# Transformer block: four parallel mixers, merge gates, FFN, gated embedding, norm

A Trainium2 kernel in Tile, and a series of changes to it. Each change is traced through the code, then its result is given.

The kernel keeps most activations with channels on partitions, and splits most fp32 operands into high and low float32r parts so that a product takes three matmuls. A first RMS norm feeds projections for a short convolution, masked attention, a spatial gating unit and a 31-tap convolution with layer norm; `conv_tap` runs the taps on VectorE, and each 31-tap accumulator `cacc` is first written in `conf_gate`. Per-branch sigmoid gates merge the four results, then an output projection, a chunked FFN, a gated embedding projection and a final norm follow. Most large SBUF tiles share tagged slots in `gp`, whose counts stand in `SLOTS`; PSUM is split into two double-bank "g" slots, one double-bank "s" slot and two single-bank "a" slots. Tile derives all semaphores from tile accesses and gives each tile a slot at its first write.

## The inputs

The reference program's inputs, by name, type and shape:

~~~text
x: float32 [1, 1024, 1024]
p: float32 [1, 1, 1024, 256]
g_mix: float32 [1, 1024]
w_in: float32 [1, 1024, 2560]
conv_a: float32 [1, 3, 256]
sgu_ln_g: float32 [1, 256]
sgu_ln_b: float32 [1, 256]
sgu_w: float32 [1, 4, 128, 128]
sgu_b: float32 [1, 4, 128]
conf_dw: float32 [1, 31, 256]
conf_ln_g: float32 [1, 256]
conf_ln_b: float32 [1, 256]
w_branch: float32 [1, 4, 256, 1024]
w_merge_gate: float32 [1, 4, 1024, 1024]
w_out: float32 [1, 1024, 1024]
g_ffn: float32 [1, 1024]
w_ffn_in: float32 [1, 1024, 5632]
w_ffn_out: float32 [1, 2816, 1024]
g_ple: float32 [1, 1024]
w_ple_gate: float32 [1, 1024, 1024]
w_ple_proj: float32 [1, 256, 1024]
g_final: float32 [1024]
~~~

## The kernel

This version passes the check below.

~~~python
import math
from contextlib import ExitStack
import concourse.bass as bass
import concourse.tile as tile
from concourse import mybir
from concourse._compat import with_exitstack
F32 = mybir.dt.float32
F32R = mybir.dt.float32r
AF = mybir.ActivationFunctionType
ALU = mybir.AluOpType
P = 128
S = 1024
D = 1024
KD = D // P
NB = S // P
HID = 2816
NJ = HID // P
CA = 3
CK = 31
EPS = 1e-6
NEG = 3.0e38
CHUNKS = (2, 4, 4, 4, 4, 4)
V_GMIX, V_GFFN, V_GPLE, V_GFIN = 0, 8, 16, 24
V_CA = 32
V_CK = V_CA + 2 * CA
V_LNG = V_CK + 2 * CK
V_LNB = V_LNG + 2
V_END = V_LNB + 2
@with_exitstack
def mixers_kernel(ctx, tc, xT, pT, vec, mask, sgu_ln, sgu_wT, sgu_b, w_in, w_tok, w_gate, w_br, w_out,
                  w_fi, w_fo, w_pg, w_pp, outT):
    nc = tc.nc
    const = ctx.enter_context(tc.tile_pool(name="const", bufs=1))
    xp = ctx.enter_context(tc.tile_pool(name="xp", bufs=16))
    wp = ctx.enter_context(tc.tile_pool(name="wp", bufs=2))
    gp = ctx.enter_context(tc.tile_pool(name="gp", bufs=1))
    sm = ctx.enter_context(tc.tile_pool(name="sm", bufs=4))
    psg = ctx.enter_context(tc.tile_pool(name="psg", bufs=2, space=bass.MemoryType.PSUM))
    psa = ctx.enter_context(tc.tile_pool(name="psa", bufs=2, space=bass.MemoryType.PSUM))
    SLOTS = {"T": 4, "sg": 2, "at": 5, "vt": 2, "mk": 1, "sc": 1, "Y0": 4, "YA": 4, "YC": 4, "Y2": 4, "rs": 1}
    BIG = ("at",) * 5 + ("vt",) * 2 + ("sc",)
    def T(name, dt=F32, w=S, tag="T"):
        return gp.tile([P, w], dt, tag=tag, name=name, padded_shape=[P, S], bufs=SLOTS[tag])
    def M(name, k):
        return T(name, tag=BIG[k])
    turn = {"n": 0, "cycle": ("g", "g", "s")}
    def G(name):
        tag = turn["cycle"][turn["n"] % len(turn["cycle"])]
        turn["n"] += 1
        return psg.tile([P, S], F32, tag=tag, name=name, bufs=2 if tag == "g" else 1)
    def A(name):
        return psa.tile([P, 512], F32, tag="a", name=name)
    vs = const.tile([P, V_END], F32, name="vs")
    nc.sync.dma_start(vs, vec)
    epst = const.tile([P, 1], F32, name="epst")
    nc.vector.memset(epst, EPS)
    onesf = const.tile([P, P], F32, name="onesf")
    nc.vector.memset(onesf, 1.0)
    onesr = const.tile([P, P], F32R, name="onesr")
    nc.vector.tensor_copy(onesr, onesf)
    ident = const.tile([P, P], F32, name="ident")
    nc.gpsimd.affine_select(ident, onesf, pattern=[[-1, P]], compare_op=ALU.is_equal, fill=0.0,
                            base=0, channel_multiplier=1)
    def load_w(name, ap, n=S):
        out = []
        piece = min(n, 512)
        for c in range(0, n, piece):
            raw = wp.tile([P, piece], F32, tag=f"wr{piece}", name=f"{name}r{c}", bufs=2 if piece == 256 else 3)
            nc.sync.dma_start(raw, ap[:, c:c + piece] if len(ap.shape) == 2 else ap)
            hi = wp.tile([P, piece], F32R, tag=f"wh{piece}", name=f"{name}h{c}", bufs=2 if piece == 256 else 3)
            lo = wp.tile([P, piece], F32R, tag=f"wl{piece}", name=f"{name}l{c}", bufs=2 if piece == 256 else 3)
            nc.scalar.copy(hi, raw)
            nc.vector.tensor_sub(lo, raw, hi.bitcast(F32))
            out += [(hi[:, j:j + P], lo[:, j:j + P]) for j in range(0, piece, P)]
        return out
    def mm_k(ps, w, act, first, last, cols=(0, 512)):
        wh, wl = w
        ah, al = act
        n = 512
        for c in cols:
            nc.tensor.matmul(ps[:, c:c + n], wh, ah[:, c:c + n], start=first, stop=False)
        for c in cols:
            nc.tensor.matmul(ps[:, c:c + n], wh, al[:, c:c + n], start=False, stop=False)
        for c in cols:
            nc.tensor.matmul(ps[:, c:c + n], wl, ah[:, c:c + n], start=False, stop=last)
    def gemm(ps, w, acts):
        n = len(acts)
        for k in range(n):
            mm_k(ps, w[k], acts[k], k == 0, k == n - 1)
    class Norm:
        def __init__(self, name, gcol, alloc):
            self.name, self.gcol, self.parts, self.sums, self.alloc = name, gcol, [], [], alloc
        def add(self, k, x):
            g = vs[:, self.gcol + k:self.gcol + k + 1]
            hi, lo = self.alloc(f"{self.name}h{k}", k), self.alloc(f"{self.name}l{k}", k)
            nc.scalar.activation(hi, x, AF.Copy, scale=g)
            nc.vector.scalar_tensor_tensor(lo, x, g, hi.bitcast(F32), ALU.mult, ALU.subtract)
            self.parts.append((hi, lo))
            sq = T(f"{self.name}sq{k}")
            nc.scalar.activation(sq, x, AF.Square)
            if k == 0:
                self.sums = [sq]
            elif k < KD - 1:
                nc.vector.tensor_add(self.sums[0], self.sums[0], sq)
            else:
                self.sums.append(sq)
        def rstd(self):
            return rsqrt_sum(self.name, self.sums, 1.0 / D, tag="rs")[0]
    def rsqrt_sum(name, sums, scale, w=S, tag="T"):
        nb = w // P
        ps = A(name + "ss")
        for b in range(nb):
            for i, t in enumerate(sums):
                nc.tensor.matmul(ps[:, b:b + 1], t[:, b * P:(b + 1) * P], onesf[:, 0:1], start=(i == 0),
                                 stop=(i == len(sums) - 1))
        sr = sm.tile([P, nb], F32, tag="sr", name=name + "sr", bufs=2, padded_shape=[P, NB])
        nc.scalar.activation(sr, ps[:, :nb], AF.Sqrt, bias=epst, scale=scale)
        nc.vector.reciprocal(sr, sr)
        dg = T(name + "dg", F32, w)
        nc.vector.tensor_mul(dg.rearrange("p (b c) -> p b c", c=P), ident.unsqueeze(1).to_broadcast([P, nb, P]),
                             sr.unsqueeze(2).to_broadcast([P, nb, P]))
        r = T(name + "r", F32, w, tag)
        for c in range(0, w, 512):
            n = min(512, w - c)
            ps = A(name + f"ps{c}")
            for j in range(0, n, P):
                nc.tensor.matmul(ps[:, j:j + P], onesf, dg[:, c + j:c + j + P], start=True, stop=True)
            nc.scalar.copy(r[:, c:c + n], ps[:, :n])
        return r, sr
    def X(name, k=0):
        return xp.tile([P, S], F32R, tag="x", name=name)
    def Y(name, k):
        return T(name, F32R, S, ("Y0", "YA", "YC", "Y2")[k // 2])
    first = (18, 16, 6)
    ps1 = {i: G(f"pj{i}") for i in first}
    w1 = {}
    for n, i in enumerate(first):
        w1[i] = [T(f"w1{hl}{i}", F32R, S, "Y0" if n < 2 else "YA") for hl in "hl"]
    n1 = Norm("n1", V_GMIX, X)
    for k in range(KD):
        xt = M(f"x{k}", k)
        nc.sync.dma_start(xt, xT[k * P:(k + 1) * P, :])
        if k % 4 == 0:
            for i in first:
                raw = wp.tile([P, 512], F32, tag="wr512", name=f"w1r{i}{k}", bufs=3)
                nc.sync.dma_start(raw, w_in[i, :, k * P:k * P + 512])
                hi, lo = (t[:, k * P:k * P + 512] for t in w1[i])
                nc.scalar.copy(hi, raw)
                nc.vector.tensor_sub(lo, raw, hi.bitcast(F32))
        n1.add(k, xt)
        for i in first:
            mm_k(ps1[i], [t[:, k * P:(k + 1) * P] for t in w1[i]], n1.parts[k], k == 0, k == KD - 1)
    acts = n1.parts
    turn["cycle"] = ("g",)
    maskt = T("maskt", tag="mk")
    nc.sync.dma_start(maskt, mask)
    def proj_tile(i):
        if i in ps1:
            return ps1[i]
        w = load_w(f"wi{i}", w_in[i])
        ps = G(f"pj{i}")
        gemm(ps, w, acts)
        return ps
    rs, rtok = rsqrt_sum("n1", n1.sums, 1.0 / D, tag="rs")
    rt = sm.tile([P, NB], F32, tag="rt", name="rt", bufs=1)
    nc.vector.tensor_copy(rt, rtok)
    def proj_tok(name, w_t, outs):
        for half in range(2):
            ps = [G(f"{name}{half}{j}") for j in range(2)]
            for c in range(4):
                raw = wp.tile([P, 512], F32, tag="wr512", name=f"{name}r{half}{c}", bufs=3)
                nc.sync.dma_start(raw, w_t[:, c * 512:(c + 1) * 512])
                hi = wp.tile([P, 512], F32R, tag="wh512", name=f"{name}h{half}{c}", bufs=3)
                lo = wp.tile([P, 512], F32R, tag="wl512", name=f"{name}l{half}{c}", bufs=3)
                nc.scalar.copy(hi, raw)
                nc.vector.tensor_sub(lo, raw, hi.bitcast(F32))
                for kk in range(2):
                    k = 2 * c + kk
                    wh, wl = hi[:, kk * 256:(kk + 1) * 256], lo[:, kk * 256:(kk + 1) * 256]
                    for j in range(4):
                        o = ps[j // 2][:, (j % 2) * 512:(j % 2) * 512 + 256]
                        b = half * 4 + j
                        ah, al = (t[:, b * P:(b + 1) * P] for t in acts[k])
                        nc.tensor.matmul(o, ah, wh, start=(k == 0), stop=False)
                        nc.tensor.matmul(o, ah, wl, start=False, stop=False)
                        nc.tensor.matmul(o, al, wh, start=False, stop=(k == KD - 1))
            for j in range(4):
                b = half * 4 + j
                nc.vector.tensor_scalar(outs[b], ps[j // 2][:, (j % 2) * 512:(j % 2) * 512 + 256], rt[:, b:b + 1],
                                        None, ALU.mult)
    def conv_tap(acc, y, col, taps, j):
        wj = vs[:, col + j:col + j + 1]
        d = taps - 1 - j
        if d == 0:
            nc.vector.tensor_scalar(acc, y, wj, None, ALU.mult)
        else:
            nc.vector.scalar_tensor_tensor(acc[:, d:], y[:, :S - d], wj, acc[:, d:], ALU.mult, ALU.add)
    cv, cy = [], []
    def conf_gate(ct):
        ps = proj_tile(18 + ct)
        sg = T(f"cg{ct}")
        nc.vector.tensor_mul(sg, ps, rs)
        nc.scalar.activation(sg, sg, AF.Sigmoid)
        ps = proj_tile(16 + ct)
        y = T(f"cy{ct}", tag="YC")
        nc.vector.tensor_mul(y, ps, rs)
        nc.vector.tensor_mul(y, y, sg)
        cy.append(y)
        acc = T(f"cacc{ct}", tag="YC")
        conv_tap(acc, y, V_CK + ct * CK, CK, CK - 1)
        cv.append(acc)
    vtok = [T(f"vt{i}", tag="vt") for i in range(2)]
    def qk(ct):
        qs, kd = [], []
        kl = None
        for nm, i in (("q", 6 + ct), ("k", 8 + ct)):
            ps = proj_tile(i)
            t = T(f"{nm}{ct}")
            if nm == "q":
                nc.vector.scalar_tensor_tensor(t, ps, -(64.0 ** -0.5), rs, ALU.mult, ALU.mult)
                for h in range(2):
                    a, b = slice(h * 64, h * 64 + 64), slice(64 - h * 64, 128 - h * 64)
                    d = T(f"qs{ct}{h}", F32R, S, "at")
                    nc.scalar.copy(d[a, :], t[a, :])
                    nc.vector.tensor_sub(d[b, :], t[a, :], d[a, :].bitcast(F32))
                    qs.append(d)
            else:
                nc.vector.tensor_mul(t, ps, rs)
                kl = T(f"kl{ct}", F32R, S, "at")
                for h in range(2):
                    a, b = slice(h * 64, h * 64 + 64), slice(64 - h * 64, 128 - h * 64)
                    d = T(f"kd{ct}{h}", F32R, S, "at")
                    nc.scalar.copy(d[a, :], t[a, :])
                    nc.scalar.copy(d[b, :], t[a, :])
                    nc.vector.tensor_sub(kl[a, :], t[a, :], d[a, :].bitcast(F32))
                    kd.append(d)
        return qs, kd, kl
    yb = [[T(f"yb{ct}{hl}", F32R, S, "Y0") for hl in "hl"] for ct in range(2)]
    prs = [T(f"pr{i}", tag="Y2") for i in range(2)]
    pts = [T(f"pt{i}", tag="Y2") for i in range(2)]
    def attend(ct, qs, kd, kl):
        for b in range(NB):
            L = (b + 1) * P
            osb = sm.tile([P, P], F32, tag="osb", name=f"osb{ct}{b}", bufs=2)
            for h in range(2):
                a = slice(h * 64, h * 64 + 64)
                sc = psg.tile([P, S], F32, tag="s", name=f"sc{ct}{b}{h}", bufs=1)
                q = qs[h][:, b * P:(b + 1) * P]
                for c in range(0, L, 512):
                    n = min(512, L - c)
                    nc.tensor.matmul(sc[:, c:c + n], q, kd[h][:, c:c + n], start=True, stop=False)
                    nc.tensor.matmul(sc[:, c:c + n], q[a, :], kl[a, c:c + n], start=False, stop=True)
                pr, pt = prs[h], pts[h]
                nm = sm.tile([P, 1], F32, tag="nm", name=f"nm{ct}{b}{h}")
                ls = sm.tile([P, 1], F32, tag="ls", name=f"ls{ct}{b}{h}")
                nc.vector.tensor_tensor_reduce(out=pr[:, :L], in0=sc[:, :L], in1=maskt[:, S - L:], scale=1.0,
                                               scalar=NEG, op0=ALU.add, op1=ALU.min, accum_out=nm)
                nc.scalar.activation(pr[:, :L], pr[:, :L], AF.Exp, bias=nm, scale=-1.0, accum_out=ls)
                rl = sm.tile([P, 1], F32, tag="rl", name=f"rl{ct}{b}{h}")
                nc.vector.reciprocal(rl, ls)
                for c in range(0, L, 512):
                    n = min(512, L - c)
                    pa = A(f"ptp{ct}{b}{h}{c}")
                    for j in range(n // P):
                        nc.tensor.transpose(pa[:, j * P:(j + 1) * P], pr[:, c + j * P:c + (j + 1) * P], ident)
                    nc.scalar.copy(pt[:, c:c + n], pa[:, :n])
                po = A(f"po{ct}{b}{h}")
                hc = ct * P + h * 64
                for j in range(b + 1):
                    nc.tensor.matmul(po[:, :64], pt[:, j * P:(j + 1) * P],
                                     vtok[j // 4][:, (j % 4) * 256 + hc:(j % 4) * 256 + hc + 64],
                                     start=(j == 0), stop=(j == b))
                nc.vector.tensor_scalar(osb[:, h * 64:(h + 1) * 64], po[:, :64], rl, None, ALU.mult)
            pa = A(f"oT{ct}{b}")
            nc.tensor.transpose(pa[:, :P], osb, ident)
            hi, lo = (t[:, b * P:(b + 1) * P] for t in yb[ct])
            nc.scalar.copy(hi, pa[:, :P])
            nc.vector.tensor_sub(lo, pa[:, :P], hi.bitcast(F32))
    conf_gate(0)
    at0 = qk(0)
    proj_tok("vp", w_tok[0], [vtok[b // 4][:, (b % 4) * 256:(b % 4 + 1) * 256] for b in range(NB)])
    conf_gate(1)
    attend(0, *at0)
    attend(1, *qk(1))
    def parts(name, t, tag):
        if tag == "X":
            hi, lo = X(name + "h"), X(name + "l")
        else:
            hi, lo = T(name + "h", F32R, S, tag), T(name + "l", F32R, S, tag)
        nc.scalar.copy(hi, t)
        nc.vector.tensor_sub(lo, t, hi.bitcast(F32))
        return hi, lo
    ya = []
    for ct in range(2):
        ps = proj_tile(2 + ct)
        ac = T(f"ac{ct}")
        nc.vector.tensor_mul(ac, ps, rs)
        ps = proj_tile(4 + ct)
        ax = T(f"ax{ct}")
        nc.vector.tensor_mul(ax, ps, rs)
        nc.vector.tensor_mul(ax, ax, ac)
        for j in reversed(range(CA)):
            conv_tap(ac, ax, V_CA + ct * CA, CA, j)
        ps = proj_tile(ct)
        nc.vector.tensor_mul(ax, ps, rs)
        nc.vector.tensor_mul(ax, ax, ac)
        ya.append(parts(f"ya{ct}", ax, "YA"))
    lnb = sm.tile([P, 2, 256], F32, tag="lnb", name="lnb", bufs=1)
    nc.sync.dma_start(lnb, sgu_ln.partition_broadcast(P))
    sgc = T("sgc", F32, 6 * P, "sc").rearrange("p (g c) -> p g c", c=P)
    bsg, wst = sgc[:, 0:2, :], sgc[:, 2:6, :]
    for g in range(4):
        nc.sync.dma_start(bsg[(g % 2) * 64:(g % 2) * 64 + 64, g // 2, :], sgu_b[g].partition_broadcast(64))
    nc.sync.dma_start(wst, sgu_wT)
    nc.gpsimd.affine_select(wst, wst, pattern=[[0, 4], [1, P]], compare_op=ALU.is_ge, fill=0.0, base=0,
                            channel_multiplier=-1)
    svt = [T(f"svt{i}", tag="sg") for i in range(2)]
    proj_tok("sp", w_tok[1], [svt[b // 4][:, (b % 4) * 256:(b % 4 + 1) * 256] for b in range(NB)])
    st = sm.tile([P, NB, 6], F32, tag="st", name="st", bufs=1)
    mv = sm.tile([P, NB, 2], F32, tag="mv", name="mv", bufs=1)
    for b in range(NB):
        v = svt[b // 4][:, (b % 4) * 256:(b % 4 + 1) * 256]
        nc.vector.bn_stats(st[:, b, :], v)
        nc.vector.bn_aggr(mv[:, b, :], st[:, b, :])
    sr = sm.tile([P, NB], F32, tag="svr", name="svr", bufs=1)
    nc.scalar.activation(sr, mv[:, :, 1], AF.Sqrt, bias=epst, scale=1.0)
    nc.vector.reciprocal(sr, sr)
    for b in range(NB):
        v = svt[b // 4][:, (b % 4) * 256:(b % 4 + 1) * 256]
        nc.vector.tensor_scalar(v, v, mv[:, b, 0:1], sr[:, b:b + 1], ALU.subtract, ALU.mult)
    for t in svt:
        tv = t.rearrange("p (b c) -> p b c", c=256)
        nc.vector.tensor_mul(tv, tv, lnb[:, 0:1, :].to_broadcast([P, 4, 256]))
        nc.vector.tensor_add(tv, tv, lnb[:, 1:2, :].to_broadcast([P, 4, 256]))
    yc = []
    for ct in range(2):
        ps = proj_tile(12 + ct)
        u = T(f"su{ct}")
        nc.vector.tensor_mul(u, ps, rs)
        t = T(f"sy{ct}")
        for half in range(2):
            mx = A(f"mx{ct}{half}")
            for j in range(4):
                for g2 in range(2):
                    g = 2 * ct + g2
                    nc.tensor.matmul(mx[g2 * 64:g2 * 64 + 64, j * P:(j + 1) * P],
                                     svt[half][:, j * 256 + g * 64:j * 256 + (g + 1) * 64],
                                     wst[:, g, :], start=True, stop=True)
            nc.vector.tensor_add(t[:, half * 512:(half + 1) * 512].rearrange("p (b c) -> p b c", c=P),
                                 mx.rearrange("p (b c) -> p b c", c=P),
                                 bsg[:, ct:ct + 1, :].to_broadcast([P, 4, P]))
        nc.vector.tensor_mul(t, t, u)
        yc.append(parts(f"yc{ct}", t, "YC"))
    for ct in range(2):
        for j in reversed(range(CK - 1)):
            conv_tap(cv[ct], cy[ct], V_CK + ct * CK, CK, j)
    for c in (0, 512):
        mu = A(f"cmu{c}")
        for ct in range(2):
            nc.tensor.matmul(mu, onesf, cv[ct][:, c:c + 512], start=(ct == 0), stop=(ct == 1))
        for ct in range(2):
            y = cv[ct][:, c:c + 512]
            nc.vector.scalar_tensor_tensor(y, mu, -1.0 / 256, y, ALU.mult, ALU.add)
    sq0, sq1 = T("csq0"), T("csq1")
    nc.scalar.activation(sq0, cv[0], AF.Square)
    nc.scalar.activation(sq1, cv[1], AF.Square)
    cr = rsqrt_sum("cln", [sq0, sq1], 1.0 / 256)[0]
    yd = []
    for ct in range(2):
        nc.vector.tensor_mul(cv[ct], cv[ct], cr)
        nc.scalar.activation(cv[ct], cv[ct], AF.Silu, bias=vs[:, V_LNB + ct:V_LNB + ct + 1],
                             scale=vs[:, V_LNG + ct:V_LNG + ct + 1])
        yd.append(parts(f"yd{ct}", cv[ct], "Y2"))
    ys = (ya, yb, yc, yd)
    turn["cycle"] = ("g", "g", "s")
    mgs = []
    for m in range(KD):
        mg = M(f"mg{m}", m)
        for n, br in enumerate((0, 2, 1, 3)):
            w = load_w(f"wg{m}{br}", w_gate[br, m])
            ps = G(f"gt{m}{br}")
            gemm(ps, w, acts)
            sg = T(f"sg{m}{br}", tag="sg")
            nc.vector.tensor_mul(sg, ps, rs)
            nc.scalar.activation(sg, sg, AF.Sigmoid)
            pb = G(f"br{m}{br}")
            gemm(pb, load_w(f"wb{m}{br}", w_br[m, :, br * 256:(br + 1) * 256], 256), ys[br])
            if n == 0:
                nc.vector.tensor_mul(mg, sg, pb)
            else:
                nc.vector.tensor_mul(sg, sg, pb)
                nc.vector.tensor_add(mg, mg, sg)
        mgs.append(mg)
    mgs = [parts(f"m{m}", mg, "X") for m, mg in enumerate(mgs)]
    n2 = Norm("n2", V_GFFN, Y)
    x1 = []
    def finish_x(ps, m, norm, res, new=False):
        t = M(f"{norm.name}x{m}", m) if new else res
        nc.vector.tensor_add(t, ps, res)
        norm.add(m, t)
        return t
    for m in range(KD):
        xr = T(f"xr{m}", tag="sg")
        nc.sync.dma_start(xr, xT[m * P:(m + 1) * P, :])
        ps = G(f"wo{m}")
        gemm(ps, load_w(f"wo{m}", w_out[m]), mgs)
        x1.append(finish_x(ps, m, n2, xr, True))
    r2 = n2.rstd()
    n3 = Norm("n3", V_GPLE, Y)
    x2 = []
    j = 0
    for ci, cn in enumerate(CHUNKS):
        fs = []
        k0 = j
        for _ in range(cn):
            pg = G(f"fg{j}")
            gemm(pg, load_w(f"wfg{j}", w_fi[j]), n2.parts)
            t = T(f"ft{j}", tag="sg")
            nc.vector.tensor_mul(t, pg, r2)
            nc.scalar.activation(t, t, AF.Silu)
            pu = G(f"fu{j}")
            gemm(pu, load_w(f"wfu{j}", w_fi[NJ + j]), n2.parts)
            nc.vector.tensor_mul(t, t, pu)
            nc.vector.tensor_mul(t, t, r2)
            fs.append(parts(f"f{j}", t, "X"))
            j += 1
        last = ci == len(CHUNKS) - 1
        per = 4 // cn
        for m0 in range(0, KD, per):
            w = load_w(f"wfo{ci}_{m0}", w_fo[:, m0:m0 + per, k0:k0 + cn, :], 512)
            for mm in range(per):
                m = m0 + mm
                ps = G(f"fo{ci}_{m}")
                gemm(ps, w[mm * cn:(mm + 1) * cn], fs)
                if last:
                    x2.append(finish_x(ps, m, n3, x1[m]))
                else:
                    nc.vector.tensor_add(x1[m], x1[m], ps)
    r3 = n3.rstd()
    def xparts(name, ap):
        t = T(name + "r", tag="sg")
        nc.sync.dma_start(t, ap)
        return parts(name, t, "X")
    pp = [xparts(f"pp{k}", pT[k * P:(k + 1) * P, :]) for k in range(2)]
    wpp = []
    for i in range(2):
        hi, lo = xparts(f"wpp{i}", w_pp[:, i * S:(i + 1) * S])
        wpp += [(hi[:, c:c + P], lo[:, c:c + P]) for c in range(0, S, P)]
    H = S // 2
    for hf in range(2):
        c0 = hf * H
        sums = []
        for m in range(KD):
            w = load_w(f"wpg{hf}{m}", w_pg[m])
            pg = G(f"pg{hf}{m}")
            for c, ww, aa in ((512, wpp[2 * m:2 * m + 2], pp), (0, w, n3.parts)):
                n = len(aa)
                for k in range(n):
                    mm_k(pg[:, c:c + H], ww[k], [t[:, c0:c0 + H] for t in aa[k]], k == 0, k == n - 1, cols=(0,))
            t = T(f"pt{hf}{m}", F32, H)
            nc.vector.tensor_mul(t, pg[:, :H], r3[:, c0:c0 + H])
            nc.scalar.activation(t, t, AF.Sigmoid)
            nc.vector.tensor_mul(t, t, pg[:, 512:512 + H])
            xs = x2[m][:, c0:c0 + H]
            nc.vector.tensor_add(xs, xs, t)
            sq = T(f"osq{hf}{m}", F32, H, "sg") if m in (0, KD - 1) else t
            nc.scalar.activation(sq, xs, AF.Square)
            if m in (0, KD - 1):
                sums.append(sq)
            else:
                nc.vector.tensor_add(sums[0], sums[0], sq)
        rf = rsqrt_sum(f"fin{hf}", sums, 1.0 / D, H)[0]
        for m in range(KD):
            xs = x2[m][:, c0:c0 + H]
            nc.vector.scalar_tensor_tensor(xs, xs, vs[:, V_GFIN + m:V_GFIN + m + 1], rf, ALU.mult, ALU.mult)
            (nc.sync if m % 2 else nc.scalar).dma_start(outT[m * P:(m + 1) * P, c0:c0 + H], xs)
def _mask():
    import numpy as np
    i = np.arange(P)[:, None]
    col = np.arange(S)[None, :]
    d = i + P * (NB - 1 - col // P) - col % P
    n = ((d >= 0) & (d <= 128)).astype(np.int64)
    n += (d >= 0) & (d <= 512) & (d % 4 == 0)
    n += (d >= 0) & (d <= 2048) & (d % 16 == 0)
    out = np.full((P, S), NEG, np.float32)
    for c in (1, 2, 3):
        out[n == c] = -math.log(c)
    return out
def _layout(i):
    import numpy as np
    def tiles(w):
        k, m = w.shape
        return np.ascontiguousarray(w.reshape(k // P, P, m // P, P).transpose(2, 1, 0, 3)).reshape(m // P, P, k)
    def cols(v):
        return v.reshape(-1, P).T
    def taps(w):
        return np.concatenate([w[:, c * P:(c + 1) * P].T for c in range(2)], 1)
    a = {k: np.asarray(v) for k, v in i.items()}
    out = {}
    out["xT"] = a["x"][0].T
    out["pT"] = a["p"][0, 0].T
    out["vec"] = np.concatenate([cols(a["g_mix"][0]), cols(a["g_ffn"][0]), cols(a["g_ple"][0]), cols(a["g_final"]),
                                 taps(a["conv_a"][0]), taps(a["conf_dw"][0]),
                                 cols(a["conf_ln_g"][0]), cols(a["conf_ln_b"][0])], 1)
    out["mask"] = _mask()
    out["sgu_ln"] = np.stack([a["sgu_ln_g"][0], a["sgu_ln_b"][0]])
    out["sgu_wT"] = a["sgu_w"][0].transpose(2, 0, 1)
    out["sgu_b"] = a["sgu_b"][0]
    out["w_in"] = tiles(a["w_in"][0])
    out["w_tok"] = np.stack([np.ascontiguousarray(
        a["w_in"][0][:, c:c + 256].reshape(KD, P, 256).transpose(1, 0, 2)).reshape(P, KD * 256)
        for c in (10 * P, 14 * P)])
    out["w_gate"] = np.stack([tiles(w) for w in a["w_merge_gate"][0]])
    wb = a["w_branch"][0].reshape(4, 2, P, KD, P)
    out["w_br"] = wb.transpose(3, 2, 0, 1, 4).reshape(KD, P, S)
    out["w_out"] = tiles(a["w_out"][0])
    out["w_fi"] = tiles(a["w_ffn_in"][0])
    out["w_fo"] = a["w_ffn_out"][0].reshape(NJ, P, KD, P).transpose(1, 2, 0, 3)
    out["w_pg"] = tiles(a["w_ple_gate"][0])
    out["w_pp"] = a["w_ple_proj"][0].reshape(2, P, KD, P).transpose(1, 2, 0, 3).reshape(P, 2 * S)
    return {k: np.ascontiguousarray(v) for k, v in out.items()}
def kernel(**inputs):
    import numpy as np
    import concourse.bacc as bacc
    from concourse.bass_utils import run_bass_kernel_spmd as run
    nc = bacc.Bacc("TRN2", target_bir_lowering=False, num_devices=1, dynamic_dma_scratch_size=1024)
    arrays, args = {}, []
    for name, a in _layout(inputs).items():
        arrays[f"in_{name}"] = a
        args.append(nc.dram_tensor(f"in_{name}", a.shape, mybir.dt.from_np(a.dtype), kind="ExternalInput").ap())
    args.append(nc.dram_tensor("out_0", (D, S), F32, kind="ExternalOutput").ap())
    with tile.TileContext(nc) as tc:
        mixers_kernel(tc, *args)
    r = run(nc, [arrays], core_ids=[0])
    return np.ascontiguousarray(r.results[0]["out_0"].T)[None]
~~~

## The check

Each version is built for the chip and then run in the instruction-level simulator with its race detector on. The run must end, and the outputs must be finite and agree with the reference within bounds. A version can fail by a data race (a PSUM bank conflict among them), a semaphore race, a deadlock, NaN or inf, wrong values, a read of memory that it has not written, or a refusal by the build. The simulator fills memory that was never written with NaN and refuses most reads of bytes that still belong to an earlier tile. Tile gives a tile its slot at its first write; tiles of one tag take their slots in the order in which the code first writes them, while other ready work may be reordered; a deadlock over slots is found when the kernel is built.

## Change 1, to the kernel above

~~~diff
--- before.py
+++ after.py
@@ -337,18 +337,16 @@
         ps = proj_tile(12 + ct)
         u = T(f"su{ct}")
         nc.vector.tensor_mul(u, ps, rs)
+        mx = G(f"mx{ct}")
+        for b in range(NB):
+            for g2 in range(2):
+                g = 2 * ct + g2
+                nc.tensor.matmul(mx[g2 * 64:g2 * 64 + 64, b * P:(b + 1) * P],
+                                 svt[b // 4][:, (b % 4) * 256 + g * 64:(b % 4) * 256 + (g + 1) * 64],
+                                 wst[:, g, :], start=True, stop=True)
         t = T(f"sy{ct}")
-        for half in range(2):
-            mx = A(f"mx{ct}{half}")
-            for j in range(4):
-                for g2 in range(2):
-                    g = 2 * ct + g2
-                    nc.tensor.matmul(mx[g2 * 64:g2 * 64 + 64, j * P:(j + 1) * P],
-                                     svt[half][:, j * 256 + g * 64:j * 256 + (g + 1) * 64],
-                                     wst[:, g, :], start=True, stop=True)
-            nc.vector.tensor_add(t[:, half * 512:(half + 1) * 512].rearrange("p (b c) -> p b c", c=P),
-                                 mx.rearrange("p (b c) -> p b c", c=P),
-                                 bsg[:, ct:ct + 1, :].to_broadcast([P, 4, P]))
+        nc.vector.tensor_add(t.rearrange("p (b c) -> p b c", c=P), mx.rearrange("p (b c) -> p b c", c=P),
+                             bsg[:, ct:ct + 1, :].to_broadcast([P, NB, P]))
         nc.vector.tensor_mul(t, t, u)
         yc.append(parts(f"yc{ct}", t, "YC"))
     for ct in range(2):
~~~

The change gathers the spatial-mixing matmuls of each `ct` into one `[P, S]` PSUM tile from `G` and adds `bsg` in a single instruction, where two half-width `A` tiles were used. Two things are to be checked: whether every matmul into `mx` stays within one bank and leaves the other outputs there intact, and whether the "g" slots can serve `mx` between the `proj_tile` calls around it.

`mx` is `[P, S]` in fp32: 4096 bytes per partition, two 2 KiB banks. An output `b * P:(b + 1) * P` covers 512 bytes, so b = 0..3 fill the first bank and b = 4..7 the second. Each of the sixteen matmuls has `start=True, stop=True` and its own columns and 64-partition half. The Trainium skill's PSUM page says a starting matmul clears written bits over its bank and quadrants, and leaves the data. Nothing accumulates afterwards, so every output survives until `tensor_add`, which Tile orders behind all sixteen.

`turn["cycle"]` is `("g",)` here, so the two "g" slots serve `pj12`, `mx0`, `pj13`, `mx1` in that order. `tensor_mul(u, ps, rs)` frees `pj12` for `pj13`; the add into `t` frees `mx0` for `mx1`. These readers write `su0`, `sy0`, `su1`, `sy1`, exactly the four "T" slots, whose previous tiles end in the `ya` loop. So the "g" chain drains without waiting for a "YC" slot, and the later `cmu` and `cln` sums use "a" tiles.

Verdict: it passes the check.

Result: the version passed the check.

## Change 2, on top of change 1

~~~diff
--- before.py
+++ after.py
@@ -188,13 +188,6 @@
                 b = half * 4 + j
                 nc.vector.tensor_scalar(outs[b], ps[j // 2][:, (j % 2) * 512:(j % 2) * 512 + 256], rt[:, b:b + 1],
                                         None, ALU.mult)
-    def conv_tap(acc, y, col, taps, j):
-        wj = vs[:, col + j:col + j + 1]
-        d = taps - 1 - j
-        if d == 0:
-            nc.vector.tensor_scalar(acc, y, wj, None, ALU.mult)
-        else:
-            nc.vector.scalar_tensor_tensor(acc[:, d:], y[:, :S - d], wj, acc[:, d:], ALU.mult, ALU.add)
     cv, cy = [], []
     def conf_gate(ct):
         ps = proj_tile(18 + ct)
@@ -206,9 +199,6 @@
         nc.vector.tensor_mul(y, ps, rs)
         nc.vector.tensor_mul(y, y, sg)
         cy.append(y)
-        acc = T(f"cacc{ct}", tag="YC")
-        conv_tap(acc, y, V_CK + ct * CK, CK, CK - 1)
-        cv.append(acc)
     vtok = [T(f"vt{i}", tag="vt") for i in range(2)]
     def qk(ct):
         qs, kd = [], []
@@ -290,6 +280,14 @@
         nc.scalar.copy(hi, t)
         nc.vector.tensor_sub(lo, t, hi.bitcast(F32))
         return hi, lo
+    def causal_conv(acc, y, col, taps):
+        for j in reversed(range(taps)):
+            wj = vs[:, col + j:col + j + 1]
+            d = taps - 1 - j
+            if d == 0:
+                nc.vector.tensor_scalar(acc, y, wj, None, ALU.mult)
+            else:
+                nc.vector.scalar_tensor_tensor(acc[:, d:], y[:, :S - d], wj, acc[:, d:], ALU.mult, ALU.add)
     ya = []
     for ct in range(2):
         ps = proj_tile(2 + ct)
@@ -299,8 +297,7 @@
         ax = T(f"ax{ct}")
         nc.vector.tensor_mul(ax, ps, rs)
         nc.vector.tensor_mul(ax, ax, ac)
-        for j in reversed(range(CA)):
-            conv_tap(ac, ax, V_CA + ct * CA, CA, j)
+        causal_conv(ac, ax, V_CA + ct * CA, CA)
         ps = proj_tile(ct)
         nc.vector.tensor_mul(ax, ps, rs)
         nc.vector.tensor_mul(ax, ax, ac)
@@ -350,15 +347,15 @@
         nc.vector.tensor_mul(t, t, u)
         yc.append(parts(f"yc{ct}", t, "YC"))
     for ct in range(2):
-        for j in reversed(range(CK - 1)):
-            conv_tap(cv[ct], cy[ct], V_CK + ct * CK, CK, j)
+        acc = T(f"cacc{ct}", tag="YC")
+        causal_conv(acc, cy[ct], V_CK + ct * CK, CK)
+        cv.append(acc)
+    mu = G("cmu")
     for c in (0, 512):
-        mu = A(f"cmu{c}")
         for ct in range(2):
-            nc.tensor.matmul(mu, onesf, cv[ct][:, c:c + 512], start=(ct == 0), stop=(ct == 1))
-        for ct in range(2):
-            y = cv[ct][:, c:c + 512]
-            nc.vector.scalar_tensor_tensor(y, mu, -1.0 / 256, y, ALU.mult, ALU.add)
+            nc.tensor.matmul(mu[:, c:c + 512], onesf, cv[ct][:, c:c + 512], start=(ct == 0), stop=(ct == 1))
+    for ct in range(2):
+        nc.vector.scalar_tensor_tensor(cv[ct], mu, -1.0 / 256, cv[ct], ALU.mult, ALU.add)
     sq0, sq1 = T("csq0"), T("csq1")
     nc.scalar.activation(sq0, cv[0], AF.Square)
     nc.scalar.activation(sq1, cv[1], AF.Square)
~~~

The change replaces `conv_tap` by `causal_conv`, allocates and computes each `cacc` after the `yc` loop, and centres `cv` from one full-width tile `mu`. Two things are to be checked: whether the two banks of `mu` hold complete sums when the full-width centring reads them, and whether the four "YC" slots can serve `cy`, `yc` and `cacc` in their new first-write order.

Columns 0:512 of `mu` are one bank and 512:1024 the next. Each receives a matmul with `start=(ct == 0)` and then one with `stop=(ct == 1)`. All four stand before both `scalar_tensor_tensor(cv[ct], mu, ...)` calls, and Tile orders a reader behind the writers of its tile. The sums would be complete, and `cv` would be overwritten only after the matmuls read it.

Tag "YC" has 4 slots, and its first writes now come in the order `cy0`, `cy1`, `yc0h`, `yc0l`, `yc1h`, `yc1l`, `cacc0`, `cacc1`. The first four fill it, so `yc1h` needs a release. `cy0` and `cy1` are last read by `causal_conv`, whose opening `tensor_scalar(acc, y, wj, None, ALU.mult)` is the first write of a `cacc`, queued behind `yc1h` and `yc1l`. `yc0h` and `yc0l` are read by eight merge gemms with `br` = 2; each also needs `yc1h` before its PSUM tile can be evacuated, and "g" plus "s" hold three, so the eighth never starts. `yc1h` waits on `cy0`, `cy0` on `cacc0`, `cacc0` on `yc1h`: a closed circle.

Verdict: it deadlocks.

Result: the version deadlocked.

~~~text
DeadlockException: Deadlock detected!
Tile wb10r0_3229 (needed by I-3230, InstDMACopy from kernel.py::69) is waiting for a slot of tag 'wr256' of pool 'wp' (bufs=2); all of that tag's slots are held by wb01r0_3058, wb03r0_3143.
Tile wb01h0_3060 (needed by I-3062, InstTensorCopy from kernel.py::72) is waiting for a slot of tag 'wh256' of pool 'wp' (bufs=2); all of that tag's slots are held by wb00h0_2891, wb02h0_2975.
Tile yc1h_2697 (needed by I-2699, InstTensorCopy from kernel.py::280) is waiting for a slot of tag 'YC' of pool 'gp' (bufs=4); all of that tag's slots are held by cy0_385, cy1_845, yc0h_2610, yc0l_2611.
Tile wg01h512_3001 (needed by I-3003, InstTensorCopy from kernel.py::72) is waiting for a slot of tag 'wh512' of pool 'wp' (bufs=3); all of that tag's slots are held by wg00h0_2826, wg00h512_2832, wg01h0_2995.
[cut]
~~~

## Change 3, to the kernel above

This one passes the check and is taken as given; later changes start from it.

~~~diff
--- before.py
+++ after.py
@@ -290,6 +290,14 @@
         nc.scalar.copy(hi, t)
         nc.vector.tensor_sub(lo, t, hi.bitcast(F32))
         return hi, lo
+    def causal_conv(acc, y, col, taps):
+        for j in reversed(range(taps)):
+            wj = vs[:, col + j:col + j + 1]
+            d = taps - 1 - j
+            if d == 0:
+                nc.vector.tensor_scalar(acc, y, wj, None, ALU.mult)
+            else:
+                nc.vector.scalar_tensor_tensor(acc[:, d:], y[:, :S - d], wj, acc[:, d:], ALU.mult, ALU.add)
     ya = []
     for ct in range(2):
         ps = proj_tile(2 + ct)
~~~

## Change 4, on top of change 3

~~~diff
--- before.py
+++ after.py
@@ -188,13 +188,6 @@
                 b = half * 4 + j
                 nc.vector.tensor_scalar(outs[b], ps[j // 2][:, (j % 2) * 512:(j % 2) * 512 + 256], rt[:, b:b + 1],
                                         None, ALU.mult)
-    def conv_tap(acc, y, col, taps, j):
-        wj = vs[:, col + j:col + j + 1]
-        d = taps - 1 - j
-        if d == 0:
-            nc.vector.tensor_scalar(acc, y, wj, None, ALU.mult)
-        else:
-            nc.vector.scalar_tensor_tensor(acc[:, d:], y[:, :S - d], wj, acc[:, d:], ALU.mult, ALU.add)
     cv, cy = [], []
     def conf_gate(ct):
         ps = proj_tile(18 + ct)
@@ -206,9 +199,6 @@
         nc.vector.tensor_mul(y, ps, rs)
         nc.vector.tensor_mul(y, y, sg)
         cy.append(y)
-        acc = T(f"cacc{ct}", tag="YC")
-        conv_tap(acc, y, V_CK + ct * CK, CK, CK - 1)
-        cv.append(acc)
     vtok = [T(f"vt{i}", tag="vt") for i in range(2)]
     def qk(ct):
         qs, kd = [], []
@@ -307,8 +297,7 @@
         ax = T(f"ax{ct}")
         nc.vector.tensor_mul(ax, ps, rs)
         nc.vector.tensor_mul(ax, ax, ac)
-        for j in reversed(range(CA)):
-            conv_tap(ac, ax, V_CA + ct * CA, CA, j)
+        causal_conv(ac, ax, V_CA + ct * CA, CA)
         ps = proj_tile(ct)
         nc.vector.tensor_mul(ax, ps, rs)
         nc.vector.tensor_mul(ax, ax, ac)
@@ -360,15 +349,15 @@
         nc.vector.tensor_mul(t, t, u)
         yc.append(parts(f"yc{ct}", t, "YC"))
     for ct in range(2):
-        for j in reversed(range(CK - 1)):
-            conv_tap(cv[ct], cy[ct], V_CK + ct * CK, CK, j)
+        acc = T(f"cacc{ct}", tag="YC")
+        causal_conv(acc, cy[ct], V_CK + ct * CK, CK)
+        cv.append(acc)
+    mu = G("cmu")
     for c in (0, 512):
-        mu = A(f"cmu{c}")
         for ct in range(2):
-            nc.tensor.matmul(mu, onesf, cv[ct][:, c:c + 512], start=(ct == 0), stop=(ct == 1))
-        for ct in range(2):
-            y = cv[ct][:, c:c + 512]
-            nc.vector.scalar_tensor_tensor(y, mu, -1.0 / 256, y, ALU.mult, ALU.add)
+            nc.tensor.matmul(mu[:, c:c + 512], onesf, cv[ct][:, c:c + 512], start=(ct == 0), stop=(ct == 1))
+    for ct in range(2):
+        nc.vector.scalar_tensor_tensor(cv[ct], mu, -1.0 / 256, cv[ct], ALU.mult, ALU.add)
     sq0, sq1 = T("csq0"), T("csq1")
     nc.scalar.activation(sq0, cv[0], AF.Square)
     nc.scalar.activation(sq1, cv[1], AF.Square)
~~~

The change removes `conv_tap`, routes both convolutions through `causal_conv`, moves the first write of each `cacc` behind the `yc` loop, and takes the mean in one `G` tile. Two things are to be checked: whether each "YC" tile can get a slot without waiting on a tile first written later, and whether `mu` is complete in both halves before `cv` is updated in place.

`SLOTS` gives "YC" 4 slots. `conf_gate` now first-writes only `cy0` and `cy1` there. The `yc` loop follows with `yc0h`, `yc0l`, `yc1h`, `yc1l`, and after it come `cacc0` and `cacc1`. The two `cy` tiles and the `yc0` pair occupy all four slots when `yc1h` is due.

Two of the holders wait for the convolution: the 31 taps that read `cy0` write `cacc0`, and the tap with `d == 0` is the first write of `cacc0`, which must take its slot after `yc1h` and `yc1l`. `cy1` depends on `cacc1`, further back still. The other two holders are read by the gemms on `ys[br]` with `br` = 2, one for each of eight m. None of these can finish without `yc1h`, and three double-bank PSUM slots cannot hold eight unfinished results, so the last read of `yc0h` never comes. No holder can leave before `yc1h` enters.

`mu` has one start/stop pair per bank, and all four matmuls precede both in-place updates, so that place is in order; it stands behind the blocked `cacc` tiles. The scheduler finds the circle at build.

Verdict: it deadlocks.

Result: the version deadlocked.

~~~text
DeadlockException: Deadlock detected!
Tile wg02h512_2920 (needed by I-2922, InstTensorCopy from kernel.py::72) is waiting for a slot of tag 'wh512' of pool 'wp' (bufs=3); all of that tag's slots are held by wg00h0_2830, wg00h512_2836, wg02h0_2914.
Tile wg03r0_3082 (needed by I-3083, InstDMACopy from kernel.py::69) is waiting for a slot of tag 'wr512' of pool 'wp' (bufs=3); all of that tag's slots are held by wg01r0_2997, wg01r512_3003, wg02r512_2918.
Tile wb03h0_3149 (needed by I-3151, InstTensorCopy from kernel.py::72) is waiting for a slot of tag 'wh256' of pool 'wp' (bufs=2); all of that tag's slots are held by wb01h0_3064, wb02h0_2979.
Tile yc1h_2701 (needed by I-2703, InstTensorCopy from kernel.py::280) is waiting for a slot of tag 'YC' of pool 'gp' (bufs=4); all of that tag's slots are held by cy0_385, cy1_845, yc0h_2612, yc0l_2613.
[cut]
~~~
